# A change to a kernel

A Trainium2 kernel in raw Bass. Each change is traced through the code before it is run; then its result is given, and at the end why.

## The inputs

From the reference program:

~~~python
D_MODEL = 1024
BATCH = 1
SEQ = 512
DEPTH = 1
DEC_BATCH = 8
DEC_SEQ = 4
PAST_LEN = 1024
PAGE_SIZE = 128
D_CONV = D_MODEL // 2
CONV_GROUPS = 8
CONV_W = 3
N_HEADS = 4
HEAD_DK = 64
HEAD_DV = 2 * HEAD_DK
D_ATTN = N_HEADS * HEAD_DV
D_MIX = D_CONV + D_ATTN
D_IN = 3 * D_CONV + 3 * D_ATTN
N_MEM = 256
MEM_HEADS = 4
MEM_DH = D_MODEL // MEM_HEADS
D_FF = 2816
FFN_W = 3
REL_BUCKETS = 32
REL_MAX_EXACT = 16
REL_MAX_DIST = 128
Q_BLOCK = 128
EPS = 1e-6
NEG = -1e30
kernel_name = "hymba_conv_diffattn_decoder_step"
~~~

The reference program's inputs, by name, type and shape:

~~~text
x_prompt: float32 [1, 512, 1024]
x_sample: float32 [8, 4, 1024]
mem_prompt: float32 [1, 256, 1024]
cache_k: float32 [1, 80, 128, 4, 128]
cache_v: float32 [1, 80, 128, 4, 128]
page_table: int32 [8, 8]
state_conv_mix: float32 [1, 8, 2, 512]
state_conv_ffn: float32 [1, 8, 2, 5632]
cache_mem_k: float32 [1, 8, 256, 4, 256]
cache_mem_v: float32 [1, 8, 256, 4, 256]
rel_bias: float32 [32, 4]
norm_mix_w: float32 [1, 1024]
w_in: float32 [1, 1024, 3072]
conv_mix_w: float32 [1, 3, 512]
conv_mix_b: float32 [1, 512]
lambda_q1: float32 [1, 64]
lambda_k1: float32 [1, 64]
lambda_q2: float32 [1, 64]
lambda_k2: float32 [1, 64]
subln_w: float32 [1, 128]
w_out: float32 [1, 1024, 1024]
norm_cross_w: float32 [1, 1024]
norm_mem_w: float32 [1, 1024]
w_cq: float32 [1, 1024, 1024]
w_ckv: float32 [1, 1024, 2048]
w_co: float32 [1, 1024, 1024]
norm_ffn_w: float32 [1, 1024]
w_up: float32 [1, 1024, 5632]
conv_ffn_w: float32 [1, 3, 5632]
conv_ffn_b: float32 [1, 5632]
w_down: float32 [1, 2816, 1024]
norm_final_w: float32 [1024]
~~~

## The kernel

This version passes the check below. Parts that the changes do not touch are left out, as marked.

~~~python
from contextlib import ExitStack
import numpy as np
import concourse.bass as bass
from concourse import mybir
F32 = mybir.dt.float32
F32R = mybir.dt.float32r
I32 = mybir.dt.int32
ALU = mybir.AluOpType
ACT = mybir.ActivationFunctionType
AX = mybir.AxisListType
P = 128
D_MODEL, SEQ, DEC_BATCH, DEC_SEQ, PAST, PAGE = 1024, 512, 8, 4, 1024, 128
D_CONV, HEADS, DK, DV, N_MEM, D_FF, BUCKETS = 512, 4, 64, 128, 256, 2816, 32
MEM_DH = D_MODEL // HEADS
EPS, NEG = 1e-6, -1e30
LAM_INIT = 0.2
KT = D_MODEL // P
CT = D_CONV // P
FT = D_FF // P
HALF_P, HALF_S = SEQ // 2, DEC_BATCH * DEC_SEQ // 2
HALF = HALF_P + HALF_S
TOK = 2 * HALF
BLOCK = [0, P, HALF + HALF_S, HALF + HALF_S + P]
NPAGES = PAST // PAGE
GROUPS, GB = 2, 4
FFN_GROUPS = [range(0, 8), range(8, 15), range(15, 22)]
DIST = 384
W_RING, W_HI_RING = 4, 3
C_PAGE_RING = 8
VEC_ROWS = 5 * KT + 3 * CT + CT + 1
V_MIX, V_CROSS, V_MEM, V_FFN, V_FINAL = 0, KT, 2 * KT, 3 * KT, 4 * KT
V_CW, V_CB, V_SUB = 5 * KT, 5 * KT + 3 * CT, 5 * KT + 4 * CT
def bucket_onehot():
    import math
    m = np.zeros((BUCKETS + 1, DIST), np.float32)
    for col in range(DIST):
        n = col - (P - 1)
        if n < 0:
            m[BUCKETS, col] = 1.0
            continue
        big = 16 + int(np.float32(np.log(np.float32(max(n, 1) / 16.0))) / np.float32(math.log(8.0)) * 16) if n >= 16 else n
        m[min(big, BUCKETS - 1), col] = 1.0
    return m
def row_columns():
    m = np.zeros((P, 5), np.float32)
    for r in range(P):
        if r % 32 < 16:
            m[r, (r % 32) // DEC_SEQ] = 1.0
        else:
            m[r, 4] = 1.0
    return m
OUT_AND_KEYS = [("out", n) for n in range(5)]
OUT_AND_KEYS += [("mem", 0), ("out", 5), ("mem", 1), ("out", 6), ("mem", 2), ("out", 7)]
OUT_AND_KEYS += [("mem", n) for n in range(3, KT)]
FFN_ORDER = []
# ... lines 56 to 66 left out
    def add(phase, kind, i, weight, row0, rows, col):
        tiles.append(dict(phase=phase, kind=kind, i=i, weight=weight, row0=row0, kt=rows // P,
                          col=col, first=all(w["phase"] != phase for w in tiles), n=len(tiles)))
# ... lines 70 to 76 left out
        for j, kind in ((1, "gc"), (2, "u"), (0, "gb")):
# ... lines 78 to 86 left out
    for phase, kind, i in FFN_ORDER:
# ... lines 88 to 92 left out
    return tiles
TILES = make_tiles()
TILE = {(t["phase"], t["kind"], t["i"]): t["n"] for t in TILES}
FIRST_BY_HALF, AFTER_IN = TILE["in", "gb", 0], TILE["out", "add", 0]
BY_HALF = range(FIRST_BY_HALF, AFTER_IN)
VALUES = range(TILE["mem", "value", 0], TILE["mem", "value", KT - 1] + 1)
def make_schedule():
    s = []
    def tile(phase, kind, i):
        s.append(("tile", TILE[phase, kind, i]))
    first, second, third = (TILE["in", "q", h] for h in range(3))
    s += [("apply", "in", 0)] + [("first_split", n, 0, 2) for n in (first, second, third)]
    s += [("part", n, 0) for n in (first, second, third)]
# ... lines 106 to 118 left out
    def keys(g, kq):
        return [("k_score", g, kq, h) for h in range(HEADS)]
# ... lines 121 to 158 left out
    def split_due():
        while parts_due:
            s.append(("split_hi", parts_due.pop()))
# ... lines 162 to 190 left out
        tile(phase, "add" if phase == "out" else "mem", n)
# ... lines 192 to 212 left out
    scale = {}
    for g in range(GROUPS):
        for kt in range(2):
# ... lines 216 to 219 left out
        scale[soft] = g
# ... lines 221 to 256 left out
    for phase, kind, n in FFN_ORDER:
# ... lines 258 to 273 left out
SCHEDULE = make_schedule()
HALVED = {step[1] for step in SCHEDULE if step[0] == "half_tile"}
PARTS = {n: sum(step[:2] == ("part", n) for step in SCHEDULE) for n in range(len(TILES))}
FILLS = {
# ... lines 278 to 284 left out
LAST_CUT = (0, HALF, TOK)
Y_PARTS = [(0, 4), (4, 7), (7, KT)]
# ... lines 287 to 289 left out
    def use(slot):
        count[slot] += 1
        return slot, count[slot] - 1
    for step in SCHEDULE:
        kind = step[0]
# ... lines 295 to 312 left out
        if kind in ("s_new", "s_norm", "s_rows"):
            uses = [held["s", step[1]]]
        if kind in ("s_out", "p_out"):
            held["out"] = use("T0" if step == ("p_out", 0) else "SB")
        if kind in ("s_out", "s_lo", "p_out", "p_lo"):
# ... lines 318 to 322 left out
        if kind in ("p_norm", "p_scale"):
# ... lines 324 to 343 left out
NUMBERED = number_fills()
PAGE_GROUPS = [(step[1], "k" if step[0] == "k_score" else "v", step[2]) for step in SCHEDULE
               if (step[0] == "k_score" and step[3] == 0) or step[0] == "s_pv"]
PAGE_AREA = [0, 1, 2, 0, 1, 2, 0, 1] + [0, 1] * 4
PAGE_TURN = [PAGE_AREA[:j].count(area) for j, area in enumerate(PAGE_AREA)]
PAGE_LATER = [next((k for k in range(j + 1, len(PAGE_AREA)) if PAGE_AREA[k] == area), None)
              for j, area in enumerate(PAGE_AREA)]
def page_place(n):
    return PAGE_AREA[n // (2 * GB)], n % (2 * GB), PAGE_TURN[n // (2 * GB)]
def self_page(g, cache, kq, b, pg):
    first = PAGE_GROUPS.index((g, cache, kq)) * 2 * GB
    return first + (pg * GB + b if cache == "v" else 2 * b + pg)
def cross_page(g, cache, kt, b):
    return ((g * 2 + (cache == "v")) * 2 + kt) * GB + b
def build(nc, t):
    ctx = ExitStack()
    with ctx:
        sems = {}
        def sem(name):
            if name not in sems:
                sems[name] = ctx.enter_context(nc.semaphore(name))
            return sems[name]
        def sb(name, shape, dtype=F32, stack=ctx, side=None):
            return stack.enter_context(nc.sbuf_tensor(name, shape, dtype, side=side))
        early = ExitStack()
        w_raw = sb("w_raw", [P, W_RING, KT, P], F32, early)
        early.close()
        w_lo = sb("w_lo", [P, W_RING, KT, P], F32R)
        w_hi = sb("w_hi", [P, W_HI_RING, KT, P], F32R)
# ... lines 373 to 379 left out
        eps = sb("eps", [P, 1])
# ... lines 381 to 385 left out
        norm_area = sb("norm_area", [P, 7 * TOK], F32, norms_rows)
# ... lines 387 to 389 left out
        def lend(area, start, shape):
            n = int(np.prod(shape))
            v = area[:, start:start + n]
            if len(shape) == 1:
                return v
            names = " ".join(f"d{i}" for i in range(len(shape)))
            return v.rearrange(f"p ({names}) -> p {names}", **{f"d{i}": m for i, m in enumerate(shape)})
# ... lines 397 to 422 left out
        new_bias = sb("new_bias", [P, GROUPS, 32], F32, one)
        q_rows = sb("q_rows", [P, HEADS, DEC_BATCH, 32], F32, one)
# ... lines 425 to 432 left out
        pre = sb("pre", [P, 2 + SEQ], F32, one)
# ... lines 434 to 442 left out
        rel = v_tok[:, 3, 0:HEADS]
# ... lines 444 to 469 left out
        three = ExitStack()
        f_prefix = sb("f_prefix", [P, 2 * FT, 16], F32, three)
        f_state = sb("f_state", [P, 2 * FT, 18], F32, three)
        up_pad = sb("up_pad", [P, 2, 2, 2 + SEQ], F32, three)
        up_pad_s = sb("up_pad_s", [P, 2, 2, DEC_BATCH, 2 + DEC_SEQ], F32, three)
        conv = sb("conv", [P, 2, TOK], F32, three)
        three.close()
        proj = [ctx.enter_context(nc.psum_tensor(f"proj{i}", [P, 2, 512], F32)) for i in range(2)]
        score = ctx.enter_context(nc.psum_tensor("score", [P, 2, 512], F32))
        bank = {"S0": score[:, 0, :], "S1": score[:, 1, :], "Y0": proj[1][:, 0, :], "SB": proj[1][:, 1, :]}
        THIRD = TILE["in", "q", 2]
        def tile_banks(n):
            return score if n == THIRD else proj[n % 2]
        unit_bank = [proj[0][:, 0, 0:HALF], proj[0][:, 1, 0:HALF], proj[1][:, 0, 0:HALF]]
        for name in ("T0", "T1"):
            bank[name] = ctx.enter_context(nc.psum_tensor(name, [P, 512], F32))[:, :]
        quads = {name: ap.rearrange("p (j c) -> p j c", c=P) for name, ap in bank.items()}
        w_loaded = [sem(f"w_loaded{i}") for i in range(W_RING)]
        w_hi_ready, w_lo_ready = sem("w_hi_ready"), sem("w_lo_ready")
        tile_done = sem("tile_done")
# ... lines 490 to 494 left out
        def page(n):
            area, at, _ = page_place(n)
            if area > 0:
                return (pages, more_pages)[area - 1][:, at * HEADS * DV:(at + 1) * HEADS * DV]
            rows = early_pages[at // GB][:, CT:KT, :].rearrange("p a b -> p (a b)")
            return rows[:, at % GB * HEADS * DV:(at % GB + 1) * HEADS * DV]
        def wait_page(eng, n):
            area, at, turn = page_place(n)
            eng.wait_ge(sem(f"page_loaded{area}_{at}"), 16 * (turn + 1))
        def wait_cross_page(eng, n):
            eng.wait_ge(sem(f"page_loaded0_{n % C_PAGE_RING}"), 16 * (PAGE_AREA.count(0) + n // C_PAGE_RING + 1))
        def wait_full(eng, use):
            eng.wait_ge(full[use[0]], use[1] + 1)
        def wait_empty(eng, use):
            if use[1] > 0:
                eng.wait_ge(free[use[0]], use[1])
        def wait_taken(eng, slot, n):
            eng.wait_ge(free[slot], n + 1)
        def wait_tile_out(eng, n):
            if n in VALUES:
                eng.wait_ge(sem("mv_out"), 2 * ((n - VALUES.start) // 4 + 1))
            elif n in BY_HALF:
                eng.wait_ge(half_out, 2 * (n - FIRST_BY_HALF) + 2)
            else:
                gone = sum(len(tiles) for tiles in (BY_HALF, VALUES) if n >= tiles.stop)
                eng.wait_ge(tile_out[n % 2], (n - gone) // 2 + 1)
        def free_dims(ap, start, dims):
            return bass.AP(ap.tensor, ap.offset + start, [list(ap.ap[0])] + [list(d) for d in dims])
        def prompt(ap):
            return free_dims(ap, 0, [(HALF + HALF_S, 2), (1, HALF_P)])
        def samples(ap):
            return ap[:, HALF_P:HALF + HALF_S].rearrange("p (a b q) -> p a b q", a=2, q=DEC_SEQ)
        def prompt_of(banks):
            return free_dims(banks, 0, [(512 + HALF_S, 2), (1, HALF_P)])
        def samples_of(banks):
            return free_dims(banks, HALF_P, [(512 - HALF_P, 2), (DEC_SEQ, GB), (1, DEC_SEQ)])
        def sums_of(u, heads=None):
            area = small[:, 56:64] if u // HEADS % 2 == 0 else small[:, 64:72]
            h = u % HEADS
            return area[:, h:h + 5:4] if heads is None else area[:, 0:heads]
        def halves(ap):
            return ap.rearrange("p (a b) -> p a b", a=2)
        def by_half(ap):
            return ap.rearrange("p (a b) -> p a b", a=2)
        def seqs(ap, lo, hi):
            return ap[:, :, lo:hi].rearrange("p (a b) q -> p a b q", a=2)
        def block_cols(ap, k, i):
            if i < 4:
                return ap[:, k, BLOCK[i]:BLOCK[i] + P]
            return ap[:, k, HALF_P:HALF + HALF_S]
        def head_rows(name, j_step, j0, n):
            return free_dims(bank[name], j0, [(j_step, n), (32, GB), (1, DEC_SEQ)])
# ... lines 547 to 550 left out
        IN_LAST, OUT_LAST = TILE["in", "gb", CT - 1], TILE["out", "add", KT - 1]
        MEM_FIRST, CQ_LAST, CO_FIRST = TILE["mem", "mem", 0], TILE["cq", "cq", KT - 1], TILE["co", "add", 0]
        norms = [s[1] for s in SCHEDULE if s[0] == "norm"] + ["final"]
        norm_w = {"in": V_MIX, "mem": V_MEM, "cq": V_CROSS, "up": V_FFN, "final": V_FINAL}
        LATE_NORMS = ["mem"]
# ... lines 556 to 558 left out
        LAST = len(TILES) - 1
        block = ctx.enter_context(nc.Block())
        @block.sync
        def _(sp):
            def load_weights(n):
                if n >= len(TILES):
                    return
                w = TILES[n]
                if n >= W_RING:
                    sp.wait_ge(tile_done, n - W_RING + 1)
                if w["kind"] == "value":
                    sp.dma_start(w_raw[:, n % W_RING, :, :], t["w_cv"][w["i"]]).then_inc(w_loaded[n % W_RING], 16)
                    return
                k0 = w["row0"] // P
                sp.dma_start(w_raw[:, n % W_RING, 0:w["kt"], :], t[w["weight"]][w["col"] // P, :, k0:k0 + w["kt"], :]
                             ).then_inc(w_loaded[n % W_RING], 16)
            def load_rows(n, k0, k1, loaded):
                sp.dma_start(w_raw[:, n, k0:k1, :], t["w_in"][TILES[n]["col"] // P, :, k0:k1, :]).then_inc(loaded, 16)
            page_at = {}
            def read_table(g, kq):
                for b in range(GB):
                    for pg in range(2):
                        slot = (4 * g + b) * NPAGES + 2 * kq + pg
                        page_at[g, kq, b, pg] = sp.value_load(page_ids[0:1, slot:slot + 1], min_val=0,
                                                              max_val=t["cache_k"].shape[0] - 1)
# ... lines 584 to 637 left out
            for step, uses, latest in NUMBERED:
                kind, arg = step[0], step[1] if len(step) > 1 else None
                if kind == "tile":
# ... lines 641 to 652 left out
                    if step[1] == CO_FIRST + 1:
                        sp.wait_ge(tile_done, CO_FIRST + 1)
                        sp.wait_ge(sem("mv_saved"), 16)
                        sp.wait_ge(sem("mk_saved"), 16)
                        sp.dma_start(f_prefix[:, :, :], t["state_conv_ffn"]).then_inc(sem("f_prefix_loaded"), 16)
                if step == ("tile", TILE["in", "q", HEADS - 1]):
# ... lines 659 to 672 left out
                if kind == "scale":
                    cols = slice(LAST_CUT[arg], LAST_CUT[arg + 1])
                    for n, (k0, k1) in enumerate(Y_PARTS):
                        sp.wait_ge(sem("y_ready"), 1 + n + len(Y_PARTS) * arg)
                        sp.dma_start(t["out_y"][:, k0:k1, cols], x[:, k0:k1, cols]).then_inc(sem("y_saved"), 16)
        @block.gpsimd
        def _(pool):
            pool.memset(rel[BUCKETS:BUCKETS + 1, :], NEG).then_inc(sem("rel_set"), 1)
            pool.wait_ge(sem("rel_set"), 1)
            pool.memset(norm_area[:, 0:P], 1.0).then_inc(sem("constants_set"), 1)
            pool.memset(eps[:, :], EPS).then_inc(sem("constants_set"), 1)
            pool.memset(q_rows[:, :, :, :], 0.0).then_inc(sem("q_rows_zero"), 1)
            pool.memset(new_bias[:, :, :], NEG).then_inc(sem("new_bias_neg"), 1)
            pool.memset(pre[:, 0:2], 0.0).then_inc(sem("pre_zero"), 1)
            pool.wait_ge(w_loaded[2], 16)
            pool.wait_ge(sem("x_loaded3"), 16)
            pool.dma_start(ident[:, :], t["const_ident"]).then_inc(sem("ident_loaded"), 16)
            pool.dma_start(onehot[0:BUCKETS + 1, :], t["const_onehot"]).then_inc(sem("bias_loaded"), 16)
            pool.dma_start(rel[0:BUCKETS, :], t["rel_bias"]).then_inc(sem("bias_loaded"), 16)
            pool.dma_start(row_cols[:, :], t["const_rows"]).then_inc(sem("rows_loaded"), 16)
            for j, name in enumerate(("lambda_q1", "lambda_k1", "lambda_q2", "lambda_k2")):
# ... lines 694 to 696 left out
            def query_rows(h):
                wait_tile_out(pool, TILE["in", "q", h])
                for c in range(2):
                    rows = slice(DK * c, DK * c + DK)
                    lo = 16 * c + 4 * h
                    if h or c:
                        pool.wait_ge(sem("q_rows_ready"), 2 * h + c)
                    pool.tensor_copy(seqs(q_rows[rows, h, :, :], lo, lo + 4), samples(q_t[rows, h, :])
                                     ).then_inc(sem("q_rows_ready"), 1)
            vp = t["out_v_prompt"][0, 0].rearrange("(i p) h d -> p i (h d)", p=P)
            vs = t["out_v_sample"][0].rearrange("b q h d -> (b q) (h d)")
            mv = t["out_mem_v"][0, 0].rearrange("(i p) h d -> p i (h d)", p=P)
            for step, uses, latest in NUMBERED:
                kind, arg = step[0], step[1] if len(step) > 1 else None
                if kind == "bias":
                    sc = t["scratch_bias"]
                    wait_taken(pool, *uses[0])
                    pool.dma_start(sc, dist_vec[0:HEADS, :]).then_inc(sem("dist_saved"), 16)
                    pool.wait_ge(sem("q_rows_zero"), 1)
                    for h in range(HEADS - 1):
                        query_rows(h)
                    pool.wait_ge(sem("dist_saved"), 16)
                    pool.dma_start(near_raw, bass.AP(sc.tensor, sc.offset, [[1, P], [DIST, HEADS], [1, 2 * P]])
                                   ).then_inc(sem("near_loaded"), 16)
                    for q in range(DEC_SEQ):
                        pool.dma_start(near_s_raw[q:P:DEC_SEQ, :],
                                       bass.AP(sc.tensor, sc.offset + DIST - 4 - 2 * P + q,
                                               [[0, 2 * GB], [DIST, HEADS], [1, P + DEC_SEQ]])
                                       ).then_inc(sem("near_loaded"), 16)
                    pool.wait_ge(sem("q_rows_ready"), 2 * (HEADS - 1))
                    pool.memset(s_keys[:, :, 16:32], 0.0).then_inc(sem("s_keys_zero"), 1)
                if kind == "new_bias":
                    pool.wait_ge(sem("near_ready"), 2)
                    pool.wait_ge(sem("new_bias_neg"), 1)
                    for g in range(GROUPS):
                        for b in range(GB):
                            if g or b:
                                pool.wait_ge(sem("new_bias_ready"), GB * g + b)
                            pool.tensor_copy(new_bias[32 * b:32 * b + 32, g, 16 * g + 4 * b:16 * g + 4 * b + 4],
                                             near_s[32 * b:32 * b + 32, P:P + DEC_SEQ]
# ... lines 737 to 757 left out
                    pool.dma_start(mv, mv_tok[:, :, :]).then_inc(sem("mv_saved"), 16)
# ... lines 759 to 773 left out
                    pool.wait_ge(sem("mv_saved"), 16)
                    pool.wait_ge(sem("mk_saved"), 16)
# ... lines 776 to 799 left out
        def _(pe):
            def values(n):
                part, quarter = divmod(n - VALUES.start, 4)
                pe.wait_ge(w_lo_ready, n + 1)
                if quarter == 0:
                    wait_tile_out(pe, VALUES.start - 2 + part)
                for j in range(2):
                    k, cols = 2 * quarter + j, slice(4 * j, 4 * j + 4)
                    w_h, w_l = w_hi[:, n % W_HI_RING, cols, :], w_lo[:, n % W_RING, cols, :]
                    for a, (act, wt) in enumerate(((a_hi, w_h), (a_lo, w_h), (a_hi, w_l))):
                        for rows in range(2):
                            mm = pe.matmul(proj[part][:, rows, :], act[:, k, rows * P:(rows + 1) * P],
                                           wt.rearrange("p a b -> p (a b)"), start=(k == 0 and a == 0),
                                           stop=(k == KT - 1 and a == 2))
                mm.then_inc(tile_done, 1)
            def tile(n, latest, k0, k1):
                w = TILES[n]
                hi, lo = split[w["phase"]]
                if n <= THIRD and k1 <= 2:
                    pe.wait_ge(sem("w_first_lo"), n + 1)
                else:
                    pe.wait_ge(w_lo_ready, n + 1)
                if n == AFTER_IN:
                    wait_tile_out(pe, AFTER_IN - 1)
                elif n == AFTER_IN + 1:
                    pe.wait_ge(half_out, 2 * len(BY_HALF) - 2)
                    wait_taken(pe, "SB", latest["SB"])
                elif n == CO_FIRST + 1:
                    wait_taken(pe, "Y0", latest["Y0"])
                    wait_taken(pe, "SB", latest["SB"])
                elif n >= 2 and n != THIRD:
                    wait_tile_out(pe, n - 2)
                width = HALF if w["phase"] != "mem" else N_MEM
                halves = 2 if w["phase"] != "mem" else 1
                for k in range(k0, k1):
                    if w["first"]:
                        if w["phase"] in ready:
                            pe.wait_ge(ready[w["phase"]], k + 1)
                        elif w["phase"] == "out" and k < CT:
                            pe.wait_ge(sem("mixer_ready"), k + 1)
                        elif w["phase"] == "out" and k == CT:
                            wait_taken(pe, *use_of["p_lo", SEQ // P - 1][0])
                        elif w["phase"] == "co":
                            if k == 0:
                                wait_taken(pe, *use_of["cs_out", GROUPS - 1][2])
                                wait_taken(pe, *use_of["cs_out", GROUPS - 1][3])
                            wait_taken(pe, *use_of["c_pv", k][0])
                        elif w["phase"].startswith("down"):
                            pe.wait_ge(sem("act_ready"), FFN_GROUPS[int(w["phase"][4:])][k] + 1)
                    w_h, w_l = w_hi[:, n % W_HI_RING, k, :], w_lo[:, n % W_RING, k, :]
                    for a, (wt, act) in enumerate(((w_h, hi), (w_h, lo), (w_l, hi))):
                        for half in range(halves):
                            mm = pe.matmul(tile_banks(n)[:, half, 0:width], wt,
                                           act[:, k, half * HALF:half * HALF + width], start=(k == 0 and a == 0),
                                           stop=(k == w["kt"] - 1 and a == 2))
                if k1 == w["kt"]:
                    mm.then_inc(tile_done, 1)
            def unit(n, half):
                m = 2 * (n - FIRST_BY_HALF) + half
                if half == 0:
                    pe.wait_ge(w_lo_ready, n + 1)
                if m >= 3:
                    pe.wait_ge(half_out, m - 2)
                else:
                    wait_tile_out(pe, FIRST_BY_HALF - (2, 2, 1)[m])
                cols, out = slice(half * HALF, (half + 1) * HALF), unit_bank[m % 3]
                for k in range(KT):
                    w_h, w_l = w_hi[:, n % W_HI_RING, k, :], w_lo[:, n % W_RING, k, :]
                    pe.matmul(out, w_h, a_hi[:, k, cols], start=(k == 0), stop=False)
                    pe.matmul(out, w_h, a_lo[:, k, cols], start=False, stop=False)
                    mm = pe.matmul(out, w_l, a_hi[:, k, cols], start=False, stop=(k == KT - 1))
                mm.then_inc(tile_done if half else half_done, 1)
            def last_half(half, part):
                hi, lo = split["down2"]
                if half == 0 and part == 0:
                    pe.wait_ge(w_lo_ready, LAST + 1)
                    wait_tile_out(pe, LAST - 2)
                kt = TILES[LAST]["kt"]
                cols = slice(LAST_CUT[half], LAST_CUT[half + 1])
                out = proj[LAST % 2][:, half, 0:cols.stop - cols.start]
                for k in range(4) if part == 0 else range(4, kt):
                    w_h, w_l = w_hi[:, LAST % W_HI_RING, k, :], w_lo[:, LAST % W_RING, k, :]
                    pe.matmul(out, w_h, hi[:, k, cols], start=(k == 0), stop=False)
                    pe.matmul(out, w_h, lo[:, k, cols], start=False, stop=False)
                    mm = pe.matmul(out, w_l, hi[:, k, cols], start=False, stop=(k == kt - 1))
                if part:
                    mm.then_inc(tile_done if half else sem("last_half_done"), 1)
            def turn(use, parts):
                wait_empty(pe, use)
                for src, col in parts:
                    rows = src.shape[0]
                    width = int(np.prod(src.shape[1:]))
                    mm = pe.transpose(bank[use[0]][0:width, col:col + rows], src, ident[0:rows, 0:rows])
                mm.then_inc(full[use[0]], 1)
            for step, uses, latest in NUMBERED:
# ... lines 895 to 907 left out
                        pe.matmul(out, ones[:, :], split_sums[:, 1, cols], start=True, stop=False)
                        pe.matmul(out, ones[:, :], split_sums[:, 0, cols], start=False, stop=True
                                  ).then_inc(full[use[0]], 1)
                elif kind == "bias":
                    pe.wait_ge(sem("ident_loaded"), 16)
                    pe.wait_ge(sem("bias_loaded"), 32)
                    pe.wait_ge(sem("rel_set"), 1)
                    wait_empty(pe, uses[0])
                    pe.matmul(bank[uses[0][0]][0:HEADS, 0:DIST], rel[0:BUCKETS + 1, :], onehot[0:BUCKETS + 1, :],
                              start=True, stop=True).then_inc(full[uses[0][0]], 1)
                elif kind == "part":
                    tile(arg, latest, step[2], step[2] + 1)
                elif kind == "unit":
# ... lines 921 to 1122 left out
        def _(act):
            chain = [0]
            squares = [0]
            def done(ins):
                chain[0] += 1
                ins.then_inc(sem("act_step"), 1)
                act.wait_ge(sem("act_step"), chain[0])
            def split_hi(n):
                if n >= len(TILES):
                    return
                kt = TILES[n]["kt"]
                act.wait_ge(w_loaded[n % W_RING], 16 * (n // W_RING + 1))
                if n >= W_HI_RING:
                    act.wait_ge(tile_done, n - W_HI_RING + 1)
                act.activation(w_hi[:, n % W_HI_RING, 0:kt, :], w_raw[:, n % W_RING, 0:kt, :],
                               ACT.Copy).then_inc(w_hi_ready, 1)
            def rstd_of(out, in_, width_scale):
                done(act.activation(out, in_, ACT.Ln, bias=eps[0:out.shape[0], 0:1], scale=width_scale))
                return act.activation(out, out, ACT.Exp, scale=-0.5)
            act.dma_start(page_ids[:, :], t["page_table"].rearrange("(o b) n -> o (b n)", o=1)).then_inc(sem("ids_loaded"), 16)
            act.preload_act_table_set("natural_log_exp_and_others")
            act.wait_ge(sem("constants_set"), 1)
            act.activation(ones[:, :], norm_area[:, 0:P], ACT.Copy).then_inc(sem("ones_set"), 1)
            for step, uses, latest in NUMBERED:
                kind, arg = step[0], step[1] if len(step) > 1 else None
                if kind == "setup_2":
                    act.dma_start(mix_prefix[:, :], t["state_conv_mix"]).then_inc(sem("mix_prefix_loaded"), 16)
                    act.dma_start(fvec[:, :], t["fvec"]).then_inc(sem("fvec_loaded"), 16)
                    act.wait_ge(sem("lam_dots"), 2)
                    act.activation(small[:, 42:44], small[:, 40:42], ACT.Exp).then_inc(sem("lam_exp"), 1)
                    act.activation(rstd2, rstd2, ACT.Exp, scale=-1.0).then_inc(sem("rstd2_ready"), 1)
                elif kind == "first_split":
                    k0, k1 = step[2:]
                    part = k1 < KT
                    act.wait_ge(sem("w_next_loaded" if arg else "w_first_loaded") if part else w_loaded[arg], 16)
                    if arg >= W_HI_RING:
                        act.wait_ge(tile_done, arg - W_HI_RING + 1)
                    act.activation(w_hi[:, arg % W_HI_RING, k0:k1, :], w_raw[:, arg, k0:k1, :], ACT.Copy
                                   ).then_inc(sem("w_first_hi") if part else w_hi_ready, 1)
                elif kind == "squares":
                    q = squares[0]
# ... lines 1164 to 1175 left out
                        wait_tile_out(act, TILE[phase, "add", step[1]])
# ... lines 1177 to 1182 left out
                elif kind == "sum_split":
                    m = norms.index(arg)
                    width = N_MEM if arg == "mem" else TOK
                    act.wait_ge(sem("sums_added"), KT * (m + 1))
                    act.activation(split_sums[:, 1, 0:width], sums[:, 0:width], ACT.Copy).then_inc(sem("sums_hi"), 1)
                elif kind == "norm":
                    act.wait_ge(sem("constants_set"), 2)
                    width = N_MEM if arg == "mem" else HALF
                    log = rstd2 if arg == "in" else rstd
                    for half, use in enumerate(uses):
                        wait_full(act, use)
                        act.activation(log[:, half * HALF:half * HALF + width], bank[use[0]][:, 0:width], ACT.Ln,
                                       bias=eps[:, 0:1], scale=1.0 / D_MODEL).then_inc(free[use[0]], 1)
                    for half, use in enumerate(uses):
                        wait_taken(act, *use)
# ... lines 1198 to 1200 left out
                elif kind == "apply":
                    k, w = step[2], vec[:, norm_w[arg] + step[2]:norm_w[arg] + step[2] + 1]
                    if arg == "final":
                        act.activation(x[:, k, :], x[:, k, :], ACT.Copy, scale=w).then_inc(ready["final"], 1)
                    elif arg != "mem":
                        if arg == "cq":
                            act.wait_ge(tile_done, OUT_LAST + 1)
                            wait_tile_out(act, TILE["out", "add", k])
                        if arg == "in":
                            act.wait_ge(sem("vec_loaded"), 16)
                            act.wait_ge(sem(f"x_loaded{k // 2}" if k else "x_first_loaded"), 16)
                        if arg == "up":
                            act.wait_ge(tile_done, CO_FIRST + 1)
                            wait_tile_out(act, TILE["co", "add", k])
                        act.activation(split[arg][0][:, k, :], x[:, k, :], ACT.Copy, scale=w
# ... lines 1216 to 1227 left out
                    act.activation(dist_vec[0:HEADS, :], bank[uses[0][0]][0:HEADS, 0:DIST], ACT.Copy
                                   ).then_inc(free[uses[0][0]], 1)
                elif kind == "split_hi":
                    split_hi(arg)
                elif kind == "conv" and step[2] == 1:
                    act.wait_ge(sem("pre_set"), 3 * (arg + 1))
                    act.wait_ge(sem("pre_zero"), 1)
                    if arg:
                        act.wait_ge(sem("mixer_ready"), arg)
                    y, (w0, bias) = mixed, (vec[:, V_CW + arg:V_CW + arg + 1], vec[:, V_CB + arg:V_CB + arg + 1])
                    act.activation(prompt(y), by_half(pre[:, 0:SEQ]), ACT.Identity, bias=bias, scale=w0
                                   ).then_inc(sem("mix_first_tap"), 1)
                    act.activation(samples(y), seqs(pre_s, 0, 4), ACT.Identity, bias=bias, scale=w0
                                   ).then_inc(sem("mix_first_tap"), 1)
                elif kind == "mix":
                    act.wait_ge(sem("mix_done"), arg + 1)
                    act.activation(b_hi[:, arg, :], mixed, ACT.Copy).then_inc(sem("mixed_hi"), 1)
                elif kind == "tile":
                    if arg in BY_HALF:
# ... lines 1247 to 1254 left out
                    if w["kind"] == "value" and quarter < 3:
                        continue
                    act.wait_ge(tile_done, arg + 1)
                    if w["kind"] == "value":
                        for rows in range(2):
# ... lines 1260 to 1400 left out
                elif kind == "final":
                    cols = slice(LAST_CUT[arg], LAST_CUT[arg + 1])
                    wait_full(act, uses[0])
                    act.activation(rstd[:, cols], bank[uses[0][0]][:, 0:cols.stop - cols.start], ACT.Ln, bias=eps[:, 0:1],
                                   scale=1.0 / D_MODEL).then_inc(free[uses[0][0]], 1)
                    wait_taken(act, *uses[0])
                    act.activation(rstd[:, cols], rstd[:, cols], ACT.Exp, scale=-0.5).then_inc(sem("rstd_ready"), 1)
        @block.vector
        def _(dve):
            chain = [0]
            squares = [0]
            def done(ins):
                chain[0] += 1
                ins.then_inc(sem("dve_step"), 1)
                dve.wait_ge(sem("dve_step"), chain[0])
            def side(ins):
                chain[0] += 1
                ins.then_inc(sem("dve_step"), 1)
            def settle():
                dve.wait_ge(sem("dve_step"), chain[0])
            def split_lo(n):
                if n >= len(TILES):
                    return
                kt = TILES[n]["kt"]
                dve.wait_ge(w_hi_ready, n + 1)
                dve.tensor_tensor(w_lo[:, n % W_RING, 0:kt, :], w_raw[:, n % W_RING, 0:kt, :],
                                  w_hi[:, n % W_HI_RING, 0:kt, :].bitcast(F32), ALU.subtract).then_inc(w_lo_ready, 1)
            def conv3(pads, outs, cols):
                w = cols[0:3]
                (pp, ps), (op, os) = pads, outs
                side(dve.scalar_tensor_tensor(out=op, in0=by_half(pp[:, 1:1 + SEQ]), scalar=w[1], in1=op,
                                              op0=ALU.mult, op1=ALU.add))
                done(dve.scalar_tensor_tensor(out=os, in0=seqs(ps, 1, 5), scalar=w[1], in1=os,
                                              op0=ALU.mult, op1=ALU.add))
                side(dve.scalar_tensor_tensor(out=op, in0=by_half(pp[:, 2:2 + SEQ]), scalar=w[2], in1=op,
                                              op0=ALU.mult, op1=ALU.add))
                return dve.scalar_tensor_tensor(out=os, in0=seqs(ps, 2, 6), scalar=w[2], in1=os,
                                                op0=ALU.mult, op1=ALU.add)
            for step, uses, latest in NUMBERED:
                kind, arg = step[0], step[1] if len(step) > 1 else None
                if kind == "first_split":
                    k0, k1 = step[2:]
                    part = k1 < KT
                    dve.wait_ge(sem("w_first_hi") if part else w_hi_ready, arg + 1)
                    dve.tensor_tensor(w_lo[:, arg, k0:k1, :], w_raw[:, arg, k0:k1, :],
                                      w_hi[:, arg % W_HI_RING, k0:k1, :].bitcast(F32), ALU.subtract
# ... lines 1447 to 1498 left out
                    def low(k):
                        dve.wait_ge(sem("normed_hi"), KT * m + k + 1)
                        hi, lo = split[arg]
                        dve.tensor_tensor(lo[:, k, cols], normed[:, k % 3, cols], hi[:, k, cols].bitcast(F32),
                                          ALU.subtract).then_inc(ready[arg], 1)
# ... lines 1504 to 1590 left out
                                          ).then_inc(tile_out[arg % 2], 1)
                    if w["phase"] == "up":
                        split_lo(arg + 2)
                elif kind == "conv" and step[2] == 0:
                    settle()
                    wait_tile_out(dve, TILE["in", "u", arg])
                    dve.wait_ge(sem("pre_zero"), 1)
                    dve.wait_ge(sem("mix_prefix_loaded"), 16)
                    dve.tensor_copy(pre_s[:, :, 0:2], mix_prefix[:, arg * 16:(arg + 1) * 16].rearrange("p (b w) -> p b w", w=2)
                                    ).then_inc(sem("pre_set"), 1)
                    dve.tensor_copy(mix_state[:, arg, 0:2], pre[:, SEQ:SEQ + 2]).then_inc(sem("pre_set"), 1)
                    dve.tensor_copy(mix_state[:, arg, 2:18].rearrange("p (b w) -> p b w", w=2), pre_s[:, :, 4:6]
                                    ).then_inc(sem("pre_set"), 1)
# ... lines 1604 to 1820 left out
_OUTS = [("y", (P, KT, TOK)), ("k", (P, HEADS, TOK)), ("v_prompt", (1, 1, SEQ, HEADS, DV)),
         ("v_sample", (1, DEC_BATCH, DEC_SEQ, HEADS, DV)), ("conv_mix", (P, CT, 18)), ("conv_ffn", (P, 2 * FT, 18)),
         ("mem_k", (P, KT, N_MEM)), ("mem_v", (1, 1, N_MEM, HEADS, MEM_DH))]
def rows(a):
    return np.ascontiguousarray(a.transpose(2, 1, 0)).reshape(a.shape[2], -1)
def returned(got):
    def both(name):
        a = rows(got[name])
        prompt = np.concatenate([a[:HALF_P], a[HALF_P + 2 * HALF_S:]])
        return prompt, np.ascontiguousarray(a[HALF_P:HALF_P + 2 * HALF_S])
    (yp, ys), (kp, ks) = both("y"), both("k")
    mix, ffn = rows(got["conv_mix"]), rows(got["conv_ffn"])
    return (yp.reshape(1, SEQ, D_MODEL), ys.reshape(DEC_BATCH, DEC_SEQ, D_MODEL), kp.reshape(1, 1, SEQ, HEADS, 2 * DK),
            got["v_prompt"], ks.reshape(1, DEC_BATCH, DEC_SEQ, HEADS, 2 * DK), got["v_sample"],
            mix[:2].reshape(1, 1, 2, D_CONV), mix[2:].reshape(1, DEC_BATCH, 2, D_CONV),
            ffn[:2].reshape(1, 1, 2, 2 * D_FF), ffn[2:].reshape(1, DEC_BATCH, 2, 2 * D_FF),
            rows(got["mem_k"]).reshape(1, 1, N_MEM, HEADS, MEM_DH), got["mem_v"])
def columns(*rows):
    return np.concatenate([np.reshape(r, (-1, P)) for r in rows]).T
# ... lines 1840 to 1861 left out
def kernel(**inputs):
# ... lines 1863 to 1870 left out
    for name, a in given.items():
        arrays[f"in_{name}"] = a
        t[name] = nc.dram_tensor(f"in_{name}", a.shape, mybir.dt.from_np(a.dtype), kind="ExternalInput").ap()
    for name, shape in _OUTS:
        t[f"out_{name}"] = nc.dram_tensor(f"out_{name}", shape, F32, kind="ExternalOutput").ap()
    t["scratch_bias"] = nc.dram_tensor("scratch_bias", (HEADS, DIST), F32, kind="Internal").ap()
# ... lines 1877 to 1880 left out
~~~

## The check

Each version is built for the chip and then run in the instruction-level simulator with its race detector on. The run must end, and the outputs must be finite and agree with the reference within bounds. A version can fail by a data race, a semaphore race, a deadlock, NaN or inf, wrong values, a read of memory that it has not written, or a refusal by the build. The simulator fills memory that was never written with NaN and refuses most reads of bytes that still belong to an earlier tile.

## Change 1, to the kernel above

~~~diff
--- before.py
+++ after.py
@@ -96,6 +96,7 @@
 FIRST_BY_HALF, AFTER_IN = TILE["in", "gb", 0], TILE["out", "add", 0]
 BY_HALF = range(FIRST_BY_HALF, AFTER_IN)
 VALUES = range(TILE["mem", "value", 0], TILE["mem", "value", KT - 1] + 1)
+FFN_FIRST = TILE[FFN_ORDER[0]]
 def make_schedule():
     s = []
     def tile(phase, kind, i):
@@ -473,6 +474,7 @@
         up_pad = sb("up_pad", [P, 2, 2, 2 + SEQ], F32, three)
         up_pad_s = sb("up_pad_s", [P, 2, 2, DEC_BATCH, 2 + DEC_SEQ], F32, three)
         conv = sb("conv", [P, 2, TOK], F32, three)
+        w_low = sb("w_low", [P, W_RING, KT, P], F32R, three)
         three.close()
         proj = [ctx.enter_context(nc.psum_tensor(f"proj{i}", [P, 2, 512], F32)) for i in range(2)]
         score = ctx.enter_context(nc.psum_tensor("score", [P, 2, 512], F32))
@@ -510,6 +512,16 @@
                 eng.wait_ge(free[use[0]], use[1])
         def wait_taken(eng, slot, n):
             eng.wait_ge(free[slot], n + 1)
+        def low(n):
+            return (w_low if n >= FFN_FIRST else w_lo)[:, n % W_RING, :, :]
+        def lo_added(n):
+            return sem(f"lo_added{n % W_RING}")
+        def wait_lo(eng, n):
+            if n >= FFN_FIRST:
+                turn = n // W_RING - (FFN_FIRST + (n - FFN_FIRST) % W_RING) // W_RING
+                eng.wait_ge(lo_added(n), 16 * (turn + 1))
+            else:
+                eng.wait_ge(w_lo_ready, n + 1)
         def wait_tile_out(eng, n):
             if n in VALUES:
                 eng.wait_ge(sem("mv_out"), 2 * ((n - VALUES.start) // 4 + 1))
@@ -677,13 +689,13 @@
                         sp.dma_start(t["out_y"][:, k0:k1, cols], x[:, k0:k1, cols]).then_inc(sem("y_saved"), 16)
         @block.gpsimd
         def _(pool):
-            pool.memset(rel[BUCKETS:BUCKETS + 1, :], NEG).then_inc(sem("rel_set"), 1)
-            pool.wait_ge(sem("rel_set"), 1)
-            pool.memset(norm_area[:, 0:P], 1.0).then_inc(sem("constants_set"), 1)
-            pool.memset(eps[:, :], EPS).then_inc(sem("constants_set"), 1)
-            pool.memset(q_rows[:, :, :, :], 0.0).then_inc(sem("q_rows_zero"), 1)
-            pool.memset(new_bias[:, :, :], NEG).then_inc(sem("new_bias_neg"), 1)
-            pool.memset(pre[:, 0:2], 0.0).then_inc(sem("pre_zero"), 1)
+            pool.memset(rel[BUCKETS:BUCKETS + 1, :], NEG).then_inc(sem("set_up"), 1)
+            pool.wait_ge(sem("set_up"), 1)
+            pool.memset(norm_area[:, 0:P], 1.0).then_inc(sem("set_up"), 1)
+            pool.memset(eps[:, :], EPS).then_inc(sem("set_up"), 1)
+            pool.memset(q_rows[:, :, :, :], 0.0).then_inc(sem("set_up"), 1)
+            pool.memset(new_bias[:, :, :], NEG).then_inc(sem("set_up"), 1)
+            pool.memset(pre[:, 0:2], 0.0).then_inc(sem("set_up"), 1)
             pool.wait_ge(w_loaded[2], 16)
             pool.wait_ge(sem("x_loaded3"), 16)
             pool.dma_start(ident[:, :], t["const_ident"]).then_inc(sem("ident_loaded"), 16)
@@ -706,13 +718,21 @@
             vp = t["out_v_prompt"][0, 0].rearrange("(i p) h d -> p i (h d)", p=P)
             vs = t["out_v_sample"][0].rearrange("b q h d -> (b q) (h d)")
             mv = t["out_mem_v"][0, 0].rearrange("(i p) h d -> p i (h d)", p=P)
+            def add_lo(n):
+                kt = TILES[n]["kt"]
+                pool.wait_ge(w_hi_ready, n + 1)
+                pool.wait_ge(sem("w_neg_ready"), n - FFN_FIRST + 1)
+                pool.dma_start(w_low[:, n % W_RING, 0:kt, :], w_raw[:, n % W_RING, 0:kt, :].bitcast(F32R), accum_op=ALU.add
+                               ).then_inc(lo_added(n), 16)
             for step, uses, latest in NUMBERED:
                 kind, arg = step[0], step[1] if len(step) > 1 else None
+                if kind == "tile" and FFN_FIRST <= arg + 2 < len(TILES):
+                    add_lo(arg + 2)
                 if kind == "bias":
                     sc = t["scratch_bias"]
                     wait_taken(pool, *uses[0])
                     pool.dma_start(sc, dist_vec[0:HEADS, :]).then_inc(sem("dist_saved"), 16)
-                    pool.wait_ge(sem("q_rows_zero"), 1)
+                    pool.wait_ge(sem("set_up"), 4)
                     for h in range(HEADS - 1):
                         query_rows(h)
                     pool.wait_ge(sem("dist_saved"), 16)
@@ -727,7 +747,7 @@
                     pool.memset(s_keys[:, :, 16:32], 0.0).then_inc(sem("s_keys_zero"), 1)
                 if kind == "new_bias":
                     pool.wait_ge(sem("near_ready"), 2)
-                    pool.wait_ge(sem("new_bias_neg"), 1)
+                    pool.wait_ge(sem("set_up"), 5)
                     for g in range(GROUPS):
                         for b in range(GB):
                             if g or b:
@@ -818,7 +838,7 @@
                 if n <= THIRD and k1 <= 2:
                     pe.wait_ge(sem("w_first_lo"), n + 1)
                 else:
-                    pe.wait_ge(w_lo_ready, n + 1)
+                    wait_lo(pe, n)
                 if n == AFTER_IN:
                     wait_tile_out(pe, AFTER_IN - 1)
                 elif n == AFTER_IN + 1:
@@ -846,7 +866,7 @@
                             wait_taken(pe, *use_of["c_pv", k][0])
                         elif w["phase"].startswith("down"):
                             pe.wait_ge(sem("act_ready"), FFN_GROUPS[int(w["phase"][4:])][k] + 1)
-                    w_h, w_l = w_hi[:, n % W_HI_RING, k, :], w_lo[:, n % W_RING, k, :]
+                    w_h, w_l = w_hi[:, n % W_HI_RING, k, :], low(n)[:, k, :]
                     for a, (wt, act) in enumerate(((w_h, hi), (w_h, lo), (w_l, hi))):
                         for half in range(halves):
                             mm = pe.matmul(tile_banks(n)[:, half, 0:width], wt,
@@ -864,7 +884,7 @@
                     wait_tile_out(pe, FIRST_BY_HALF - (2, 2, 1)[m])
                 cols, out = slice(half * HALF, (half + 1) * HALF), unit_bank[m % 3]
                 for k in range(KT):
-                    w_h, w_l = w_hi[:, n % W_HI_RING, k, :], w_lo[:, n % W_RING, k, :]
+                    w_h, w_l = w_hi[:, n % W_HI_RING, k, :], low(n)[:, k, :]
                     pe.matmul(out, w_h, a_hi[:, k, cols], start=(k == 0), stop=False)
                     pe.matmul(out, w_h, a_lo[:, k, cols], start=False, stop=False)
                     mm = pe.matmul(out, w_l, a_hi[:, k, cols], start=False, stop=(k == KT - 1))
@@ -872,13 +892,13 @@
             def last_half(half, part):
                 hi, lo = split["down2"]
                 if half == 0 and part == 0:
-                    pe.wait_ge(w_lo_ready, LAST + 1)
+                    wait_lo(pe, LAST)
                     wait_tile_out(pe, LAST - 2)
                 kt = TILES[LAST]["kt"]
                 cols = slice(LAST_CUT[half], LAST_CUT[half + 1])
                 out = proj[LAST % 2][:, half, 0:cols.stop - cols.start]
                 for k in range(4) if part == 0 else range(4, kt):
-                    w_h, w_l = w_hi[:, LAST % W_HI_RING, k, :], w_lo[:, LAST % W_RING, k, :]
+                    w_h, w_l = w_hi[:, LAST % W_HI_RING, k, :], low(LAST)[:, k, :]
                     pe.matmul(out, w_h, hi[:, k, cols], start=(k == 0), stop=False)
                     pe.matmul(out, w_h, lo[:, k, cols], start=False, stop=False)
                     mm = pe.matmul(out, w_l, hi[:, k, cols], start=False, stop=(k == kt - 1))
@@ -911,7 +931,7 @@
                 elif kind == "bias":
                     pe.wait_ge(sem("ident_loaded"), 16)
                     pe.wait_ge(sem("bias_loaded"), 32)
-                    pe.wait_ge(sem("rel_set"), 1)
+                    pe.wait_ge(sem("set_up"), 1)
                     wait_empty(pe, uses[0])
                     pe.matmul(bank[uses[0][0]][0:HEADS, 0:DIST], rel[0:BUCKETS + 1, :], onehot[0:BUCKETS + 1, :],
                               start=True, stop=True).then_inc(full[uses[0][0]], 1)
@@ -1136,12 +1156,21 @@
                     act.wait_ge(tile_done, n - W_HI_RING + 1)
                 act.activation(w_hi[:, n % W_HI_RING, 0:kt, :], w_raw[:, n % W_RING, 0:kt, :],
                                ACT.Copy).then_inc(w_hi_ready, 1)
+                if n >= FFN_FIRST:
+                    if n == FFN_FIRST:
+                        act.wait_ge(tile_done, CO_FIRST + 1)
+                        act.wait_ge(sem("mv_saved"), 16)
+                        act.wait_ge(sem("mk_saved"), 16)
+                    if n >= FFN_FIRST + W_RING:
+                        act.wait_ge(tile_done, n - W_RING + 1)
+                    act.activation(w_low[:, n % W_RING, 0:kt, :], w_raw[:, n % W_RING, 0:kt, :],
+                                   ACT.Copy, scale=-1.0).then_inc(sem("w_neg_ready"), 1)
             def rstd_of(out, in_, width_scale):
                 done(act.activation(out, in_, ACT.Ln, bias=eps[0:out.shape[0], 0:1], scale=width_scale))
                 return act.activation(out, out, ACT.Exp, scale=-0.5)
             act.dma_start(page_ids[:, :], t["page_table"].rearrange("(o b) n -> o (b n)", o=1)).then_inc(sem("ids_loaded"), 16)
             act.preload_act_table_set("natural_log_exp_and_others")
-            act.wait_ge(sem("constants_set"), 1)
+            act.wait_ge(sem("set_up"), 2)
             act.activation(ones[:, :], norm_area[:, 0:P], ACT.Copy).then_inc(sem("ones_set"), 1)
             for step, uses, latest in NUMBERED:
                 kind, arg = step[0], step[1] if len(step) > 1 else None
@@ -1186,7 +1215,7 @@
                     act.wait_ge(sem("sums_added"), KT * (m + 1))
                     act.activation(split_sums[:, 1, 0:width], sums[:, 0:width], ACT.Copy).then_inc(sem("sums_hi"), 1)
                 elif kind == "norm":
-                    act.wait_ge(sem("constants_set"), 2)
+                    act.wait_ge(sem("set_up"), 3)
                     width = N_MEM if arg == "mem" else HALF
                     log = rstd2 if arg == "in" else rstd
                     for half, use in enumerate(uses):
@@ -1231,7 +1260,7 @@
                     split_hi(arg)
                 elif kind == "conv" and step[2] == 1:
                     act.wait_ge(sem("pre_set"), 3 * (arg + 1))
-                    act.wait_ge(sem("pre_zero"), 1)
+                    act.wait_ge(sem("set_up"), 6)
                     if arg:
                         act.wait_ge(sem("mixer_ready"), arg)
                     y, (w0, bias) = mixed, (vec[:, V_CW + arg:V_CW + arg + 1], vec[:, V_CB + arg:V_CB + arg + 1])
@@ -1419,7 +1448,7 @@
             def settle():
                 dve.wait_ge(sem("dve_step"), chain[0])
             def split_lo(n):
-                if n >= len(TILES):
+                if n >= FFN_FIRST:
                     return
                 kt = TILES[n]["kt"]
                 dve.wait_ge(w_hi_ready, n + 1)
@@ -1594,7 +1623,7 @@
                 elif kind == "conv" and step[2] == 0:
                     settle()
                     wait_tile_out(dve, TILE["in", "u", arg])
-                    dve.wait_ge(sem("pre_zero"), 1)
+                    dve.wait_ge(sem("set_up"), 6)
                     dve.wait_ge(sem("mix_prefix_loaded"), 16)
                     dve.tensor_copy(pre_s[:, :, 0:2], mix_prefix[:, arg * 16:(arg + 1) * 16].rearrange("p (b w) -> p b w", w=2)
                                     ).then_inc(sem("pre_set"), 1)
~~~

### Trace

1. The hunks in order.
- `FFN_FIRST = TILE[FFN_ORDER[0]]`: index of the first FFN tile, F below.
- `w_low`, [P, 4, 8, 128] F32R, added to stack `three`.
- `low`, `lo_added` (semaphores `lo_added0..3`), `wait_lo`.
- Six Pool memsets now increment one semaphore, `set_up`.
- `add_lo`: accumulate DMA from `w_raw` into `w_low`, issued at step ("tile", n-2); `q_rows_zero` wait becomes `set_up` 4.
- `new_bias_neg` wait becomes `set_up` 5.
- PE `tile` and `last_half`: `wait_lo` and `low(n)`; `unit`: `low(n)`; PE `bias` waits `set_up` 1.
- ACT `split_hi`: a Copy with `scale=-1.0` from `w_raw` into `w_low`, incrementing `w_neg_ready`.
- ACT waits become `set_up` 2, 3, 6.
- DVE `split_lo` returns for n >= F; DVE `conv` waits `set_up` 6.

2. Counts of `set_up`. In issue order: `rel` 1, `norm_area` 2, `eps` 3, `q_rows` 4, `new_bias` 5, `pre` 6. The waits are Pool and PE 1 (`rel`), ACT 2 (`ones`), ACT 3 (`eps`), Pool 4 and 5, ACT and DVE 6. Each number matches its buffer, and 6 is reached, so no wait hangs.

3. Can different increments meet these waits? Value 1 is fixed by `pool.wait_ge(sem("set_up"), 1)` before the second memset. Value 6 needs all six. Values 2 to 5 rest on completion order among five memsets with no wait between them. The Trainium skill (GPSIMD Engine Reference) states that each core starts the next instruction once its own share of the previous one is done, and that an instruction completes when all eight cores have finished, idle ones included. Every core therefore passes memset N before N+1, so N+1 cannot complete on all cores before N. The same page's warning concerns a following Pool instruction reading another core's partitions; these memsets read nothing. One engine increments, by 1, in order: the waits are each met by one increment. A residual risk stays with how strictly the detector treats Pool order.

4. Space. `w_low` takes 4 × 8 × 128 × 4 = 16384 bytes per partition. Stack `three` held 2816 + 3168 + 8224 + 768 + 4352 = 19328 bytes and now holds 35712. It is closed at once, and its bytes overlay earlier areas. Stacks `one` and `two` are mostly left out; the total cannot be formed and the overlaid tensors cannot be named. The first write to `w_low` takes the same three waits as the `f_prefix` load: `tile_done` CO_FIRST+1, `mv_saved` 16, `mk_saved` 16. Whether those cover the extra 16 KiB is decided by lines left out.

5. `w_raw` against `w_lo`. `early.close()` directly follows `w_raw`, and `w_lo` of the same size comes next, so the two share bytes; `split_lo` subtracts in place. In the passing code slot n % 4 is last used by tile n's matmuls, hence the only guard of the reload: `sp.wait_ge(tile_done, n - W_RING + 1)`. New readers of `w_raw` slot n % 4 are the ACT negated copy and the accumulate DMA. Does the load of tile n+4 overtake them? It waits `tile_done` n+1; PE tile n waits `wait_lo(pe, n)`, the completion of the DMA; the DMA waited `w_neg_ready`. The chain covers both readers.

6. `w_low` slot reuse. ACT writes slot n % 4 after `act.wait_ge(tile_done, n - W_RING + 1)` for n >= F+4; the earlier `tile_done` n-2 in `split_hi` already implies it. Tile n-4's matmuls followed the DMA for n-4. The DMA for n waits `w_neg_ready` n-F+1: 1 for n = F, 2 for F+1, and so on, one ACT increment per tile. Its read of `w_raw` is ordered after the load through `w_hi_ready` n+1, which follows `w_loaded`. One DMA per `lo_added` semaphore is in flight at a time, so each 16 belongs to one transfer.

7. The `turn` formula: `n // 4 - (F + (n - F) % 4) // 4`. With n = F + r + 4j it gives j for any F. Take F % 4 = 2, F = 50: n = 50 gives 12 − 12 = 0; n = 52 gives 13 − 13 = 0; n = 54 gives 13 − 12 = 1; n = 56 gives 14 − 13 = 1. The last tile, j = (LAST−F)//4, gets 16(j+1), the count of DMAs on that slot. `add_lo(arg + 2)` covers n = F to LAST provided steps of kind "tile" exist for F−2 to LAST−2; the schedule is left out, but DVE's `split_lo(arg + 2)` on the same kind has the same reach.

8. Deadlock? F−8 is CO_FIRST if the co phase has KT tiles. `split_hi(F)` already waits `tile_done` F−2, above CO_FIRST+1. `mv_saved` comes from a Pool DMA at an earlier step, and Pool itself blocks in `add_lo(F)` only at tile F−2. Pool now blocks at each FFN tile step on ACT's `split_hi(n)`, which waits on PE tile n−3; PE tile n waits on Pool. All edges point to lower tile numbers. Pool's other FFN work and the place of `split_hi` in the schedule are left out. `w_lo_ready` stops at F; the printed remaining waits on it (`values`, `unit`) have n < F.

9. Legality. The Trainium skill (DMA: Bandwidth & Descriptors) ties accumulate and cast to the GpSimd queue, says a float32r source is read as float32, and says a float32r destination always casts. `pool.dma_start(..., accum_op=ALU.add)` is on the right queue for both. Whether cast and accumulate may be combined in one DMA, the Trainium skill does not say. The ACT write into an F32R tile has the operand form of the `w_hi` Copy, plus an immediate scale.

10. Values. `w_hi` holds r(w), w rounded to F32R by the Copy; that rounding is why `split_lo` computes w − r(w). The new Copy writes r(−w) = −r(w) into `w_low`. The DMA adds the source into it. If the source is read as float32, the sum is w − r(w), and a cast on write rounds it as DVE's write to `w_lo` did; the result equals the old low part. If the cast rounds the source before the add, the sum is r(w) − r(w) = 0 and the third matmul `(w_l, hi)` contributes nothing for all FFN tiles, an error of F32R rounding size in `out_y` and `conv_ffn`. The `.bitcast(F32R)` on the source makes it a float32r source, which by the page in step 9 is read as float32; that fits the first reading. The printed lines do not fix the order. All bytes 0:kt are written by ACT before the add, so nothing unwritten is read.

11. Weighing. No fault is certain from the printed lines. Possible ones, by time met: a build refusal of accumulate into F32R or of 16 KiB more SBUF (steps 4, 9); a detector objection to `set_up` values 2 to 5 (step 3); a race of the first `w_low` write with an overlaid tensor (step 4); a lost low part (step 10). The riskiest new access is the accumulate DMA into `w_low`, closed by `pool.wait_ge(sem("w_neg_ready"), n - FFN_FIRST + 1)` before it and `wait_lo` after it. The forecast is a pass, held with modest confidence, with a build refusal as the nearest alternative.

Verdict before the run: it passes the check (chance of passing: 50 in 100).

### Result

The version passed the check. It also gave the right result on a Trainium2 chip.

## Why change 1 passed

A near version read memory that it had not written, or went out of bounds:

~~~text
RuntimeError: Attempt to read data for sbuf tensor w_lo (id: 7) accessed memory that's potentially conflicting with
  - w_raw (line 368, 
~~~

From that version to this one (the hunks that bear on the fault; one other is left out):

~~~diff
--- before.py
+++ after.py
@@ -475,5 +475,5 @@
         up_pad_s = sb("up_pad_s", [P, 2, 2, DEC_BATCH, 2 + DEC_SEQ], F32, three)
         conv = sb("conv", [P, 2, TOK], F32, three)
-        w_neg = sb("w_neg", [P, 2, KT, P], F32, three)
+        w_low = sb("w_low", [P, W_RING, KT, P], F32R, three)
         three.close()
         proj = [ctx.enter_context(nc.psum_tensor(f"proj{i}", [P, 2, 512], F32)) for i in range(2)]
@@ -513,4 +513,6 @@
         def wait_taken(eng, slot, n):
             eng.wait_ge(free[slot], n + 1)
+        def low(n):
+            return (w_low if n >= FFN_FIRST else w_lo)[:, n % W_RING, :, :]
         def lo_added(n):
             return sem(f"lo_added{n % W_RING}")
@@ -721,5 +723,5 @@
                 pool.wait_ge(w_hi_ready, n + 1)
                 pool.wait_ge(sem("w_neg_ready"), n - FFN_FIRST + 1)
-                pool.dma_start(w_raw[:, n % W_RING, 0:kt, :], w_neg[:, n % 2, 0:kt, :], accum_op=ALU.add
+                pool.dma_start(w_low[:, n % W_RING, 0:kt, :], w_raw[:, n % W_RING, 0:kt, :].bitcast(F32R), accum_op=ALU.add
                                ).then_inc(lo_added(n), 16)
             for step, uses, latest in NUMBERED:
@@ -865,5 +867,5 @@
                         elif w["phase"].startswith("down"):
                             pe.wait_ge(sem("act_ready"), FFN_GROUPS[int(w["phase"][4:])][k] + 1)
-                    w_h, w_l = w_hi[:, n % W_HI_RING, k, :], w_lo[:, n % W_RING, k, :]
+                    w_h, w_l = w_hi[:, n % W_HI_RING, k, :], low(n)[:, k, :]
                     for a, (wt, act) in enumerate(((w_h, hi), (w_h, lo), (w_l, hi))):
                         for half in range(halves):
@@ -897,5 +899,5 @@
                 out = proj[LAST % 2][:, half, 0:cols.stop - cols.start]
                 for k in range(4) if part == 0 else range(4, kt):
-                    w_h, w_l = w_hi[:, LAST % W_HI_RING, k, :], w_lo[:, LAST % W_RING, k, :]
+                    w_h, w_l = w_hi[:, LAST % W_HI_RING, k, :], low(LAST)[:, k, :]
                     pe.matmul(out, w_h, hi[:, k, cols], start=(k == 0), stop=False)
                     pe.matmul(out, w_h, lo[:, k, cols], start=False, stop=False)
@@ -1160,7 +1162,7 @@
                         act.wait_ge(sem("mv_saved"), 16)
                         act.wait_ge(sem("mk_saved"), 16)
-                    if n >= FFN_FIRST + 2:
-                        wait_lo(act, n - 2)
-                    act.activation(w_neg[:, n % 2, 0:kt, :].bitcast(F32R), w_raw[:, n % W_RING, 0:kt, :],
+                    if n >= FFN_FIRST + W_RING:
+                        act.wait_ge(tile_done, n - W_RING + 1)
+                    act.activation(w_low[:, n % W_RING, 0:kt, :], w_raw[:, n % W_RING, 0:kt, :],
                                    ACT.Copy, scale=-1.0).then_inc(sem("w_neg_ready"), 1)
             def rstd_of(out, in_, width_scale):
~~~

The most fragile place is the name under which PE reads the low weights. `w_raw` is released by `early.close()` and `w_lo` is allocated next, on the same bytes, as the message's "potentially conflicting with - w_raw" confirms. Each `load_weights` writes the slot as `w_raw`. In the kernel before the change `split_lo` then rewrites it as `w_lo`, and PE reads after `w_lo_ready`.

This change stops `split_lo` at `FFN_FIRST`. The near version added `w_neg` into `w_raw` by DMA and kept `w_lo[:, n % W_RING, k, :]` in the matmuls, so nothing wrote `w_lo` after the load. The simulator's rule, seen in the message, refuses most reads of bytes that belong to another tensor. The reader is likely the first FFN tile's matmul; the message does not name it. The near version on a chip: not run.

Here `low(n)` returns `w_low` for `n >= FFN_FIRST`. The ACT Copy with `scale=-1.0` writes `w_low[:, n % W_RING, 0:kt, :]`, the DMA adds into it after `w_neg_ready`, and PE reads it after `wait_lo`. Slot reuse is guarded by `act.wait_ge(tile_done, n - W_RING + 1)`, which the earlier `tile_done` wait in `split_hi` already implies. The chip run also gave the right result.

The trace in hindsight. One remark in step 7 does not hold on the printed lines: the only printed `split_lo(arg + 2)` stands under `if w["phase"] == "up":`, so it does not show the same reach as `add_lo(arg + 2)`. Steps 5, 6 and 10 decided it: the shared bytes of `w_raw` and `w_lo`, the waits around `w_low`, and ACT's write before the add. The trace did not state that `low(n)` is what keeps PE off the unwritten `w_lo`. The result settles the space and overlay doubt (step 4), the detector's view of `set_up` 2 to 5 (step 3) and the build's acceptance of the accumulate into F32R (step 9). For step 10 it shows only that outputs stay within bounds. Steps 4, 7 and 8 rested on left-out lines; F = 50 was an assumed value.

To carry over. When a change removes or replaces the instruction that writes one of two tensors sharing bytes, list every remaining reader and check that the last write before it uses the reader's tensor name, since the simulator refuses most reads otherwise.
